# A change to a kernel

A Trainium2 kernel in raw Bass. Each change is traced through the code before it is run; then its result is given, and at the end why.

## The inputs

From the reference program:

~~~python
D_MODEL = 2048
BATCH = 1
SEQ = 256
DEPTH = 1
DEC_BATCH = 8
DEC_SEQ = 4
PAST_LEN = 256
PAGE_SIZE = 128
D_MIX = D_MODEL
CONV_CH = D_MIX // 2
CONV_W = 31
N_HEADS = 8
HEAD_DIM = (D_MIX - CONV_CH) // N_HEADS
ATT_W = N_HEADS * HEAD_DIM
ROT_DIM = HEAD_DIM // 4
ROPE_THETA = 500000.0
WINDOWS = (128, 512, 2048)
DILATIONS = (1, 4, 16)
Q_BLOCK = 128
WIN_MAX = max(WINDOWS)
ATT_SCALE = HEAD_DIM ** -0.5
IN_COLS = 2 * CONV_CH + 3 * ATT_W
N_ADA = 6
PEER_HEADS = 8
PEER_NKEYS = 128
PEER_DK = 128
PEER_TOPK = 16
N_EXPERTS = PEER_NKEYS * PEER_NKEYS
TOK_BLOCK = 128
EPS = 1e-6
kernel_name = 'hymba_conformer_dilated_peer_decode_step'
_drawn_inputs = setup_inputs
def setup_inputs(seed: int = 0) -> dict:
    key = jax.random.key(seed)
    ks = jax.random.split(key, 24)
    def nrm(k, shape, scale):
        return jax.random.normal(k, shape, jnp.float32) * scale
    lw = min(WIN_MAX, PAST_LEN)
    return {
        'x_prompt': nrm(ks[0], (BATCH, SEQ, D_MODEL), 1.0),
        'x_sample': nrm(ks[1], (DEC_BATCH, DEC_SEQ, D_MODEL), 1.0),
        'cache_k': nrm(ks[2], (DEPTH, DEC_BATCH, lw, N_HEADS, HEAD_DIM), 1.0),
        'cache_v': nrm(ks[3], (DEPTH, DEC_BATCH, lw, N_HEADS, HEAD_DIM), 1.0),
        'state_conv': nrm(ks[4], (DEPTH, DEC_BATCH, CONV_W - 1, CONV_CH), 0.5),
        'c_prompt': nrm(ks[5], (BATCH, D_MODEL), 1.0),
        'c_sample': nrm(ks[6], (DEC_BATCH, D_MODEL), 1.0),
        'w_ada': nrm(ks[7], (DEPTH, D_MODEL, N_ADA * D_MODEL), 0.1 * D_MODEL ** -0.5),
        'b_ada': nrm(ks[8], (DEPTH, N_ADA * D_MODEL), 0.01),
        'norm1_g': 1.0 + nrm(ks[9], (DEPTH, D_MODEL), 0.02),
        'w_in': nrm(ks[10], (DEPTH, D_MODEL, IN_COLS), D_MODEL ** -0.5),
        'conv_w': nrm(ks[11], (DEPTH, CONV_W, CONV_CH), CONV_W ** -0.5),
        'conv_b': nrm(ks[12], (DEPTH, CONV_CH), 0.01),
        'conv_ln_g': 1.0 + nrm(ks[13], (DEPTH, CONV_CH), 0.02),
        'conv_ln_b': nrm(ks[14], (DEPTH, CONV_CH), 0.01),
        'attn_out_g': 1.0 + nrm(ks[15], (DEPTH, N_HEADS, HEAD_DIM), 0.02),
        'w_out': nrm(ks[16], (DEPTH, D_MIX, D_MODEL), D_MIX ** -0.5),
        'norm2_g': 1.0 + nrm(ks[17], (DEPTH, D_MODEL), 0.02),
        'peer_wq': nrm(ks[18], (DEPTH, D_MODEL, PEER_HEADS * 2 * PEER_DK), D_MODEL ** -0.5),
        'peer_keys': nrm(ks[19], (DEPTH, PEER_HEADS, 2, PEER_NKEYS, PEER_DK), PEER_DK ** -0.5),
        'peer_u': nrm(ks[20], (DEPTH, N_EXPERTS, D_MODEL), D_MODEL ** -0.5),
        'peer_v': nrm(ks[21], (DEPTH, N_EXPERTS, D_MODEL), PEER_HEADS ** -0.5),
        'final_g': 1.0 + nrm(ks[22], (D_MODEL,), 0.02),
    }
def setup_inputs(seed=0):
    import zlib
    import numpy as np
    out = dict(_drawn_inputs(seed))
    spreads = {}
    factors = {'conv_b': 3.907,
     'conv_ln_g': 25.892,
     'conv_ln_b': 52.957,
     'final_g': 22.194,
     'attn_out_g': 18.397,
     'norm2_g': 14.639}
    for name, (base, spread) in spreads.items():
        noise = np.random.default_rng([zlib.crc32(name.encode()), seed]).standard_normal(out[name].shape)
        drawn = base * np.exp(spread * noise) if base else spread * noise
        out[name] = jnp.asarray(drawn.astype(out[name].dtype))
    for name, factor in factors.items():
        out[name] = (out[name] * factor).astype(out[name].dtype)
    return out
~~~

## The kernel

This version passes the check below. Parts that the changes do not touch are left out, as marked.

~~~python
from contextlib import ExitStack
import concourse.bass as bass
from concourse import mybir
F32 = mybir.dt.float32
F32R = mybir.dt.float32r
U32 = mybir.dt.uint32
ALU = mybir.AluOpType
ACT = mybir.ActivationFunctionType
AX_X = mybir.AxisListType.X
P = 128
D = 2048
KC = D // P
SEQ = 256
DB, DS = 8, 4
TS = DB * DS
T = SEQ + TS
NC = 1 + DB
PAST = 256
CONV_W = 31
HIST = CONV_W - 1
CT = 8
GW_P = HIST + SEQ
GW_S = HIST + DS
GW = GW_P + DB * GW_S
H = 8
E = 128
# ... lines 27 to 29 left out
N_ADA = 6
TOPK = 16
NK = 128
HALF = NK // 2
TB = 32
TBLKS = T // TB
CHUNK = 4
CHUNKS = HALF // CHUNK
NEG = -3.0e38
UNIT = 1024
TOK_TILES = ((0, 128), (128, 128), (256, 32))
ADA_TILES = N_ADA * D // 512
ADA_FIRST = 8
ADA_MIXER = 12
Q_GLU = 2 * ADA_FIRST
Q_QKV = Q_GLU + CT
Q_ADA_MIXER = Q_QKV + 12
Q_OUT = Q_ADA_MIXER + 2 * ADA_MIXER
Q_ADA_LAST = Q_OUT + KC // 2
Q_WQ = Q_ADA_LAST + 2 * (ADA_TILES - ADA_FIRST - ADA_MIXER)
Q_PEER = Q_WQ + KC // 2
# ... lines 51 to 58 stand in the diff
V_CW = 80
V_ADA = V_CW + CT * CONV_W
V_N = V_ADA + N_ADA * KC
# ... lines 62 to 66 left out
def layer_kernel(nc, xT_d, cT_d, glu0_d, w_ada_d, w_in_d, w_out_d, w_q_d, keys_d, u_d, v_d, ck_d, cv_d,
# ... lines 68 to 71 left out
    def at(name, shape, dt, offset):
        return nc.alloc_sbuf_tensor_at(name, shape, dt, offset=offset)
# ... lines 74 to 81 left out
    hi = [sb(f"hi{s}", [P, UNIT], F32R) for s in range(4)]
    lo = [sb(f"lo{s}", [P, UNIT], F32R) for s in range(4)]
    act_hi_at = base[0]
# ... lines 85 to 89 left out
    mods = sb("mods", [P, N_ADA * KC, NC])
# ... lines 91 to 93 left out
    m_a1 = sb("m_a1", [P, KC, NC])
    m_a2 = sb("m_a2", [P, KC, NC])
    m_g2 = sb("m_g2", [P, KC, NC])
    m_g5 = sb("m_g5", [P, KC, NC])
    tmp_s = sb("tmp_s", [P, 2, TS])
    small = sb("small", [P, 64])
    cT = sb("cT", [P, KC, NC])
    c_split = sb("c_split", [P, KC, 2 * NC], F32R)
    ada_row = [sb(f"ada_row{b}", [2 * NC, 512]) for b in range(2)]
    zone = base[0]
    glu = at("glu", [P, CT, GW], F32, zone)
    cache = [at(f"cache{s}", [P, UNIT], F32, zone + 4096 * s) for s in range(4)]
    conv_y = at("conv_y", [P, CT, T], F32, zone + 17920)
    qkvT = at("qkvT", [P, 3 * H, T], F32, zone + 27136)
    v_tok = at("v_tok", [P, 3, H * E], F32, zone + 54784)
# ... lines 109 to 123 stand in the diff
    qpT = at("qpT", [P, KC, T], F32, zone)
    s_tm = at("s_tm", [P, 2 * H, NK], F32, zone + 18432)
    s_work = at("s_work", [P, 2 * H, NK], F32, zone + 45568)
# ... lines 127 to 155 left out
    ident, ones = consts[:, K_ID:K_ID + P], consts[:, K_ONE:K_ONE + P]
    iota = consts[:, K_IOTA:K_IOTA + NK]
    with ExitStack() as ctx:
        def sem(name):
            return ctx.enter_context(nc.semaphore(name))
        zb = ctx.enter_context(nc.psum_tensor("zb", [P, 4, 512], F32))
        vb = ctx.enter_context(nc.psum_tensor("vb", [P, 4, 512], F32))
        raw_in = [sem(f"raw_in{s}") for s in range(4)]
        cache_in = [sem(f"cache_in{s}") for s in range(4)]
        hi_ready = sem("hi_ready")
        lo_ready = sem("lo_ready")
        unit_used = sem("unit_used")
# ... lines 168 to 177 left out
        row_copied = sem("row_copied")
        row_turned = sem("row_turned")
        mods_ready = sem("mods_ready")
# ... lines 181 to 194 left out
        conv_done = sem("conv_done")
        prod_step = sem("prod_step")
        conv_s_done = sem("conv_s_done")
        hist_out = sem("hist_out")
# ... lines 199 to 203 left out
        ln_sqsum = sem("ln_sqsum")
# ... lines 205 to 208 left out
        cache_used = sem("cache_used")
        score_ready = sem("score_ready")
        masked = sem("masked")
        neg_max = sem("neg_max")
        exp_done = sem("exp_done")
# ... lines 214 to 221 stand in the diff
        o_sum = sem("o_sum")
        o_normed = sem("o_normed")
        x1_step = sem("x1_step")
# ... lines 225 to 257 left out
        def load(sp, q, s, dst_src):
            sp.wait_ge(lo_ready, 4 * q + s + 1)
            sp.dma_start(raw[s][:, :] if dst_src[0] is None else dst_src[0], dst_src[1]).then_inc(raw_in[s], 16)
        def split_hi(act, q, s):
            act.wait_ge(raw_in[s], 16 * q + 16)
            act.wait_ge(unit_used, 4 * q + s + 1)
            act.activation(hi[s][:, :], raw[s][:, :], ACT.Copy).then_inc(hi_ready, 1)
        def split_lo(dve, q, s):
            dve.wait_ge(hi_ready, 4 * q + s + 1)
            dve.tensor_tensor(lo[s][:, :], raw[s][:, :], hi[s][:, :].bitcast(F32), ALU.subtract) \
                .then_inc(lo_ready, 1)
        def project(pe, q, parity, tile=None):
            for s in range(4):
# ... lines 271 to 273 left out
                pe.wait_ge(lo_ready, 4 * q + s + 5)
# ... lines 275 to 280 left out
                last.then_inc(unit_used, 1)
# ... lines 282 to 317 left out
        def _(pool):
            pool.wait_ge(vecs_in, 16)
            pool.wait_ge(mods_ready, ADA_FIRST + 2)
            with pool.Fori(0, CT) as ct:
# ... lines 322 to 325 left out
                taps = bass.AP(taps.tensor, taps.offset, [list(taps.ap[0]), [0, DB], [0, DS], [1, CONV_W]])
                out = prod[:, :, :].rearrange("p (b s) w -> p b s w", b=DB)
                pool.tensor_tensor(out, window, taps, ALU.mult).then_inc(prod_step, 1)
                for k, n in enumerate((16, 8, 4, 2)):
# ... lines 330 to 334 left out
                pool.tensor_tensor(conv_y[:, bass.ds(ct, 1), SEQ:T].rearrange("p c t -> p t c"), prod[:, :, 0:1],
                                   prod[:, :, 1:2], ALU.add).then_inc(conv_s_done, 1)
                pool.wait_ge(conv_s_done, ct + 1)
            pool.dma_start(convp_out, glu[:, :, SEQ:GW_P]).then_inc(hist_out, 16)
            for ct in range(CT):
                src = glu[:, ct, GW_P:GW].rearrange("p (b w) -> p b w", b=DB)[:, :, DS:GW_S]
                pool.dma_start(convs_out[:, ct], src).then_inc(hist_out, 16)
            pool.wait_ge(qkv_evac, KV_PAIRS)
# ... lines 343 to 348 stand in the diff
            pool.dma_start(spill_d, xT[:, :, :].rearrange("p k t -> p (k t)")).then_inc(spilled, 16)
            for b in range(2):
                pool.wait_ge(g2_out[b], 16 * ((TBLKS + 1 - b) // 2))
            pool.memset(acc[:, :, :], 0.0).then_inc(acc_zero, 1)
            with pool.Fori(0, CHUNKS) as c:
# ... lines 354 to 366 left out
        def _(act):
            def quad_hi(q):
                for s in range(4):
                    split_hi(act, q, s)
            eps = consts[:, K_EPS:K_EPS + 1]
            def root(total, n, ready, k):
                act.wait_ge(ready, k)
                act.activation(rs[:, :], total, ACT.Sqrt, bias=eps, scale=1.0 / n).then_inc(root_ready, 1)
            for dst, src, arrived in ((cT[:, :, :], cT_d, c_in), (xT[:, :, :], xT_d, x_in),
                                      (consts[:, :], consts_d, consts_in), (vecs[:, :], vecs_d, vecs_in),
                                      (glu[:, :, :], glu0_d, glu0_in), (masks[:, :], masks_d, masks_in)):
                act.dma_start(dst, src).then_inc(arrived, 16)
            act.sem_inc(z_free, 4)
            act.sem_inc(row_copied, 2)
# ... lines 381 to 383 left out
            act.activation(cT[:, :, :], cT[:, :, :], ACT.Silu).then_inc(silu_done, 1)
            act.wait_ge(x_in, 16)
            act.activation(sq[:, :, :], xT[:, :, :], ACT.Square).then_inc(sq_ready, 1)
# ... lines 387 to 400 stand in the diff
            with act.Fori(0, CT // 2) as m:
                for b in range(2):
                    j = 2 * m + b
                    quad_hi(Q_GLU + 1 + j)
                    act.wait_ge(glu_ready, j + 1)
                    act.activation(sig[:, :], zb[:, 2 * b + 1, 0:T], ACT.Sigmoid).then_inc(sig_ready, 1)
            with act.Fori(0, 2) as m:
                for k in range(6):
                    j = 6 * m + k
                    quad_hi(Q_QKV + 1 + j)
                    pair = zb[:, 2 * (k % 2):2 * (k % 2) + 2, 0:T]
                    act.activation(qkvT[:, bass.ds(2 * j, 2), :], pair, ACT.Copy).then_inc(qkv_evac, 1)
            act.wait_ge(rope_done, 5)
            for g in range(6):
                n = TOK_TILES[g // 2][1]
                act.wait_ge(v_turned, g + 1)
                act.activation(v_tok[0:n, g // 2, 512 * (g % 2):512 * (g % 2) + 512], vb[0:n, g % 4, :], ACT.Copy) \
                    .then_inc(v_copied, 1)
# ... lines 419 to 437 stand in the diff
                for lo_c, hi_c, c in JOB_COLS[sample]:
# ... lines 439 to 464 stand in the diff
                                   vb[:, 3, 256:384].rearrange("p (h t) -> p h t", h=4), ACT.Copy) \
# ... lines 466 to 471 stand in the diff
            act.activation(sq_head[:, 0:4, :], zb[:, :, 0:T], ACT.Sqrt, bias=eps, scale=1.0 / E)
            act.activation(sq_head[:, 4:8, :], vb[:, :, 0:T], ACT.Sqrt, bias=eps, scale=1.0 / E) \
                .then_inc(root_ready, 1)
            act.wait_ge(ln_z, 1)
            for ct in range(CT):
# ... lines 477 to 481 left out
            act.activation(act_hi[:, 0:CT, :], conv_y[:, :, :], ACT.Copy).then_inc(h_hi, 1)
            act.wait_ge(o_normed, 1)
            act.activation(act_hi[:, CT:KC, :], oT, ACT.Copy).then_inc(h_hi, 1)
            with act.Fori(0, KC // 2) as j:
                quad_hi(Q_OUT + 1 + j)
# ... lines 487 to 495 stand in the diff
            with act.Fori(0, KC // 4) as m:
                for b in range(2):
                    quad_hi(Q_WQ + 1 + 2 * m + b)
                    act.activation(qpT[:, bass.ds(4 * m + 2 * b, 2), :], zb[:, 2 * b:2 * b + 2, 0:T], ACT.Copy) \
                        .then_inc(qp_copied, 1)
            def score_copy(tt):
# ... lines 502 to 505 left out
                act.activation(s_tm[0:n, :, :].rearrange("p (b k) d -> p b (k d)", b=4), vb[0:n, :, :], ACT.Copy) \
# ... lines 507 to 512 left out
            for tt, (t0, n) in enumerate(TOK_TILES):
# ... lines 514 to 520 left out
            def gate_block(blk, b, first):
                if not first:
                    act.wait_ge(g2_out[b], 8 * blk - 8 * b)
                for k in range(4):
# ... lines 525 to 527 left out
                    for half, out in enumerate((G[:, :, bass.ds(blk, 1), :, 8 * k:8 * k + 8]
                                                .rearrange("p c b e t -> p t (c b) e"),
                                                stage[b][:, :, :, 8 * k:8 * k + 8].rearrange("p c e t -> p t c e"))):
                        src = rows[:, :, HALF * half:HALF * (half + 1)].rearrange("p t (c e) -> p t c e", e=CHUNK)
# ... lines 532 to 543 left out
            def gelu(pair, b):
                act.wait_ge(w_ready, pair + 1)
                act.activation(gl[b][:, :, :], zb[:, 2 * b:2 * b + 2, 0:T], ACT.Gelu).then_inc(gelu_done, 1)
# ... lines 547 to 552 left out
            with act.Fori(0, (PAIRS - 2) // 2) as m:
# ... lines 554 to 558 left out
            root(zb[:, 0, 0:T], D, stat_ready, 3)
        @block.tensor
        def _(pe):
            pe.sem_inc(unit_used, 4)
            pe.sem_inc(row_turned, 2)
            pe.sem_inc(g_ready, 2)
            def channel_sum(out, src, chunks, done):
                for k in range(chunks):
                    last = pe.matmul(out, ones, src[:, k, :], start=(k == 0), stop=(k == chunks - 1))
                last.then_inc(done, 1)
            pe.wait_ge(consts_in, 16)
            pe.wait_ge(sq_ready, 1)
# ... lines 571 to 588 stand in the diff
                    at_c = 64 * b + NC * c
# ... lines 590 to 598 stand in the diff
                    project(pe, Q_GLU + 2 * m + b, b, 2 * (2 * m + b))
            with pe.Fori(0, 6) as m:
                for b in range(2):
                    project(pe, Q_QKV + 2 * m + b, b, 2 * CT + 2 * (2 * m + b))
            pe.wait_ge(masks_in, 16)
            with pe.Fori(0, 4) as i:
                pe.wait_ge(qkv_evac, 2 * i + 2)
                pe.wait_ge(rope_done, i + 1)
                for t in range(4):
                    last = pe.matmul(vb[:, t, 0:T], masks[0:ROT, M_PERM:M_PERM + P],
                                     qkvT[0:ROT, 4 * i + t, :], start=True, stop=True)
# ... lines 610 to 612 left out
            for g in range(6):
# ... lines 614 to 616 left out
                for h in range(4):
                    last = pe.transpose(vb[0:n, g % 4, P * h:P * h + P],
                                        qkvT[:, 2 * H + 4 * (g % 2) + h, t0:t0 + n], ident)
                last.then_inc(v_turned, 1)
# ... lines 621 to 658 stand in the diff
                if n:
                    pe.wait_ge(pT_ready, n)
                pe.transpose(vb[:, 2, 0:128], ex[n % 2][:, 0:128], ident)
                pe.transpose(vb[:, 2, 128:256], ex[n % 2][:, 128:256], ident)
                if sample:
                    last = pe.transpose(vb[0:TS, 2, 256:384], ex[n % 2][:, 256:288], ident)
# ... lines 665 to 709 stand in the diff
                bank = (zb if h < 4 else vb)[:, h % 4, 0:T]
                last = pe.matmul(bank, ones, sq_at[:, h, :], start=True, stop=True)
            last.then_inc(o_sum, 1)
            pe.wait_ge(h_split, 2)
            with pe.Fori(0, KC // 4) as m:
                for b in range(2):
# ... lines 716 to 724 stand in the diff
                for b in range(2):
                    project(pe, Q_WQ + 2 * m + b, b, 2 * (CT + 12 + KC // 2) + 2 * (2 * m + b))
            def key_scores(tt):
# ... lines 728 to 730 left out
                for hp in range(2 * H):
                    last = pe.matmul(vb[0:n, hp // 4, P * (hp % 4):P * (hp % 4) + P], qpT[:, hp, t0:t0 + n],
# ... lines 733 to 737 left out
            for tt, (t0, n) in enumerate(TOK_TILES):
# ... lines 739 to 754 left out
            def mix_experts(i, b, q):
                pe.wait_ge(w_ready, i + 3)
                for s in range(4):
                    pe.wait_ge(lo_ready, 4 * q + s + 5)
# ... lines 759 to 769 left out
                    last.then_inc(unit_used, 1)
# ... lines 771 to 785 left out
        def _(dve):
# ... lines 787 to 792 left out
            def quad_lo(q):
                for s in range(4):
                    split_lo(dve, q, s)
# ... lines 796 to 802 left out
            def modulate(op, by):
                mark(dve.tensor_tensor(hF[:, :, 0:SEQ], hF[:, :, 0:SEQ], by[:, :, 0:1].to_broadcast([P, KC, SEQ]), op))
                view = hF[:, :, SEQ:T].rearrange("p k (b s) -> p k b s", b=DB)
                return dve.tensor_tensor(view, view, by[:, :, 1:NC].unsqueeze(3).to_broadcast([P, KC, DB, DS]), op)
            def part_lo(k0, k1, src):
                return dve.tensor_tensor(act_lo[:, k0:k1, :], src, act_hi[:, k0:k1, :].bitcast(F32), ALU.subtract)
            dve.sem_inc(lo_ready, 4)
            dve.sem_inc(mods_ready, 2)
# ... lines 811 to 816 left out
            dve.tensor_copy(c_split[:, :, 0:NC], cT[:, :, :]).then_inc(c_ready, 1)
            dve.wait_ge(c_ready, 1)
            dve.tensor_tensor(c_split[:, :, NC:2 * NC], cT[:, :, :], c_split[:, :, 0:NC].bitcast(F32), ALU.subtract) \
                .then_inc(c_ready, 1)
            dve.wait_ge(x_in, 16)
            inverse_rms(1)
# ... lines 823 to 839 stand in the diff
            def scale_rows(out, i, g):
                mark(dve.scalar_tensor_tensor(out[:, :, :], mod(i), 1.0,
                                              vecs[:, g:g + KC].unsqueeze(2).to_broadcast([P, KC, NC]),
# ... lines 843 to 853 left out
            with dve.Fori(0, CT // 2) as m:
                for b in range(2):
                    j = 2 * m + b
                    quad_lo(Q_GLU + 1 + j)
                    dve.wait_ge(sig_ready, j + 1)
                    row = glu[:, bass.ds(j, 1), :]
                    dve.tensor_tensor(row[:, :, HIST:GW_P], zb[:, 2 * b:2 * b + 1, 0:SEQ],
                                      sig[:, 0:SEQ].unsqueeze(1), ALU.mult).then_inc(z_half, 1)
# ... lines 862 to 867 left out
            dve.wait_ge(z_half, CT)
# ... lines 869 to 886 left out
            dve.wait_ge(conv_s_done, CT)
            dve.tensor_tensor(conv_y[:, :, SEQ:T], conv_y[:, :, SEQ:T],
                              vecs[:, V_CB:V_CB + CT].unsqueeze(2).to_broadcast([P, CT, TS]), ALU.add) \
                .then_inc(conv_done, 1)
            dve.wait_ge(masks_in, 16)
            cos, sin = (over(masks[0:ROT, c:c + T], 4) for c in (M_RC, M_RS))
            with dve.Fori(0, 4) as i:
                rows = qkvT[0:ROT, bass.ds(4 * i, 4), :]
                dve.wait_ge(rope_perm, i + 1)
                dve.tensor_tensor(r_t[:, :, :], vb[0:ROT, :, 0:T], sin, ALU.mult).then_inc(rope_step, 1)
# ... lines 897 to 904 left out
            def front(n):
                sample = JOBS[n][1]
# ... lines 907 to 909 left out
                dve.wait_ge(score_ready, n + 1)
                dve.scalar_tensor_tensor(sc[n % 2][:, 0:width], vb[:, n % 2, 0:width], SCALE,
                                         masks[:, neg:neg + width], ALU.mult, ALU.add).then_inc(masked, 1)
                dve.wait_ge(masked, n + 1)
# ... lines 914 to 917 left out
            def back(n):
                sample = JOBS[n][1]
                cnt = M_CS if sample else M_CP
                dve.wait_ge(exp_done, n + 1)
                for c0, c1, c in JOB_COLS[sample]:
                    col = small[:, 6 * n + c + 2:6 * n + c + 3]
                    mark(dve.tensor_tensor_reduce(ex[n % 2][:, c0:c1], ex[n % 2][:, c0:c1],
                                                  masks[:, cnt + c0:cnt + c1], 1.0, 0.0, ALU.mult, ALU.add, col))
                settle()
                for c0, c1, c in JOB_COLS[sample]:
                    mark(dve.reciprocal(small[:, 6 * n + c + 4:6 * n + c + 5], small[:, 6 * n + c + 2:6 * n + c + 3]))
                settle()
                for c0, c1, c in JOB_COLS[sample]:
                    last = dve.tensor_scalar(ex[n % 2][:, c0:c1], ex[n % 2][:, c0:c1],
                                             small[:, 6 * n + c + 4:6 * n + c + 5], None, ALU.mult)
                last.then_inc(prob_ready, 1)
# ... lines 934 to 945 stand in the diff
            dve.wait_ge(root_ready, 3)
            mark(dve.reciprocal(sq_head[:, :, :], sq_head[:, :, :]))
# ... lines 948 to 953 left out
            part_lo(0, CT, conv_y[:, :, :])
            dve.wait_ge(h_hi, 3)
            dve.wait_ge(o_normed, 1)
            part_lo(CT, KC, oT).then_inc(h_split, 1)
            with dve.Fori(0, KC // 4) as m:
                for b in range(2):
                    j = 2 * m + b
                    quad_lo(Q_OUT + 1 + j)
                    dve.wait_ge(unit_used, 4 * (Q_OUT + j) + 8)
                    for t in range(2):
                        gate = m_g2[:, bass.ds(2 * j + t, 1), 0]
                        x = xT[:, bass.ds(2 * j + t, 1), 0:SEQ]
                        dve.scalar_tensor_tensor(x, zb[:, 2 * b + t:2 * b + t + 1, 0:SEQ], gate, x, ALU.mult, ALU.add)
                    dve.wait_ge(x1_tile, j + 1)
                    for t in range(2):
                        gate = m_g2[:, bass.ds(2 * j + t, 1), 1:NC].rearrange("p k b -> p (k b)")
                        last = dve.tensor_tensor(tmp_s[:, t, :].rearrange("p (b s) -> p b s", b=DB),
                                                 zb[:, 2 * b + t, SEQ:T].rearrange("p (b s) -> p b s", b=DB),
                                                 gate.unsqueeze(2).to_broadcast([P, DB, DS]), ALU.mult)
# ... lines 973 to 975 left out
                    x = xT[:, bass.ds(2 * j, 2), SEQ:T]
# ... lines 977 to 979 left out
            inverse_rms(4)
            times_rms()
# ... lines 982 to 990 stand in the diff
            dve.wait_ge(mods_ready, ADA_TILES + 2)
            gate_rows(m_g5, 5)
            with dve.Fori(0, KC // 2) as j:
                quad_lo(Q_WQ + 1 + j)
                dve.wait_ge(qp_copied, j + 1)
                dve.sem_inc(z_free, 2)
            for tt, (t0, n) in enumerate(TOK_TILES):
# ... lines 998 to 1085 left out
            def add_sums(pair, q, s, q_next):
                for d in range(2):
                    if d == 0:
                        dve.wait_ge(vb_ready, 4 * pair + s + 1)
                    else:
                        if s and q_next is not None:
                            split_lo(dve, q_next, s - 1)
                        dve.wait_ge(unit_used, 4 * q + s + 5)
                    out = acc[:, 4 * s + 2 * d:4 * s + 2 * d + 2, :]
                    dve.tensor_tensor(out, out, vb[:, 2 * d:2 * d + 2, 0:T], ALU.add).then_inc(vb_free, 2)
# ... lines 1096 to 1132 left out
def kernel(**a):
# ... lines 1134 to 1152 left out
    for at, v in ((V_G1, a["norm1_g"]), (V_G2, a["norm2_g"]), (V_GF, a["final_g"]), (V_LNG, a["conv_ln_g"]),
                  (V_LNB, a["conv_ln_b"]), (V_CB, a["conv_b"]), (V_AG, a["attn_out_g"]), (V_ADA, a["b_ada"])):
# ... lines 1155 to 1161 left out
    consts[:2 * NC, K_SEL:K_SEL + NC] = np.tile(np.eye(NC), (2, 1))
# ... lines 1163 to 1172 left out
    sample = np.concatenate([patterns(PAST + s - np.arange(PAST)[None]),
# ... lines 1174 to 1206 left out
~~~

## The check

Each version is built for the chip and then run in the instruction-level simulator with its race detector on. The run must end, and the outputs must be finite and agree with the reference within bounds. A version can fail by a data race, a semaphore race, a deadlock, NaN or inf, wrong values, a read of memory that it has not written, or a refusal by the build. The simulator fills memory that was never written with NaN and refuses most reads of bytes that still belong to an earlier tile.

## Change 1, to the kernel above

~~~diff
--- before.py
+++ after.py
@@ -51,8 +51,11 @@
 PAIRS = NK // 2
 KV_PAIRS = 3 * H // 2
 G_GROUPS = T // 8
+ZB = TS + DS
 JOBS = [(0, 0), (1, 0), (2, 0), (3, 0), (0, 1), (4, 0), (5, 0), (6, 0), (7, 0), (1, 1)]
 ADA_BESIDE = (1, 1, 1, 2, 1, 1, 1, 1, 2, 1)
+def ada_steps(n):
+    return range(2 * sum(ADA_BESIDE[:n]), 2 * sum(ADA_BESIDE[:n + 1]))
 JOB_COLS = (((0, 128, 0), (128, 384, 1)), ((0, 288, 0),))
 V_G1, V_G2, V_GF = 0, 16, 32
 V_LNG, V_LNB, V_CB, V_AG = 48, 56, 64, 72
@@ -109,15 +112,17 @@
     sc = [at(f"sc{b}", [P, 384], F32, zone + 67072 + 1536 * b) for b in range(2)]
     ex = [at(f"ex{b}", [P, 384], F32, zone + 70144 + 1536 * b) for b in range(2)]
     pT = at("pT", [P, 384], F32, zone + 73216)
-    sT = at("sT", [P, 384], F32, zone + 74752)
+    o_row = at("o_row", [P, P], F32, zone + 74752)
     prod = at("prod", [P, TS, CONV_W], F32, zone + 67072)
     sig = at("sig", [P, T], F32, zone + 71040)
     masks = at("masks", [P, M_N], F32, zone + 76288)
+    zq = at("zq", [P, 4, DB * ZB], F32, zone + 84480)
     keysT = at("keysT", [P, 2 * H, NK], F32, zone + 78592)
     r_t = at("r_t", [ROT, 4, T], F32, zone + 54784)
     sq_head = at("sq_head", [P, H, T], F32, zone + 27136)
     sq = at("sq", [P, KC, T], F32, act_hi_at)
     sq_ln = at("sq_ln", [P, CT, T], F32, act_hi_at)
+    zp = at("zp", [P, 2 * 4, DB * ZB], F32, act_hi_at + 9216)
     sq_at = at("sq_at", [P, H, T], F32, act_hi_at + 18432 + 9216)
     hF = at("hF", [P, KC, T], F32, zone + 27136)
     oT = qkvT[:, 2 * H:3 * H, :]
@@ -214,8 +219,10 @@
         prob_ready = sem("prob_ready")
         prob_turned = sem("prob_turned")
         pT_ready = sem("pT_ready")
-        sT_ready = sem("sT_ready")
-        sT_copied = sem("sT_copied")
+        zero_ready = sem("zero_ready")
+        zq_ready = sem("zq_ready")
+        o_rows = sem("o_rows")
+        o_rows_copied = sem("o_rows_copied")
         o_ready = sem("o_ready")
         o_copied = sem("o_copied")
         o_sq = sem("o_sq")
@@ -343,6 +350,24 @@
             pool.dma_start(v_out, qkvT[:, 2 * H:3 * H, :]).then_inc(v_out_done, 16)
             pool.wait_ge(rope_done, 5)
             pool.dma_start(k_out, qkvT[:, H:2 * H, :]).then_inc(k_out_done, 16)
+            pool.wait_ge(unit_used, 4 * Q_ADA_MIXER + 4)
+            pool.memset(zq[:, :, :], 0.0).then_inc(zero_ready, 1)
+            pool.memset(zp[:, :, :], 0.0).then_inc(zero_ready, 1)
+            pool.wait_ge(conv_done, 1)
+            pool.wait_ge(hist_out, 16 * (1 + CT))
+            pool.wait_ge(zero_ready, 2)
+            for n in range(32):
+                if n in (4, 12):
+                    g = n // 8
+                    if g:
+                        pool.wait_ge(score_ready, 5)
+                    pool.tensor_copy(zq[:, :, :].rearrange("p h (b x) -> p h b x", x=ZB)[:, :, :, 0:DS],
+                                     qkvT[:, 4 * g:4 * g + 4, SEQ:T].rearrange("p h (b s) -> p h b s", b=DB)) \
+                        .then_inc(zq_ready, 1)
+                if n >= 4:
+                    pool.wait_ge(cache_used, n - 3)
+                src = (ck_d, cv_d)[n // 8 % 2][4 * (n // 16) + n % 8 // 2, n % 2]
+                pool.dma_start(cache[n % 4][:, :], src).then_inc(cache_in[n % 4], 16)
             pool.wait_ge(prob_ready, len(JOBS))
             pool.dma_start(keysT[:, :, :], keys_d).then_inc(keys_in, 16)
             pool.wait_ge(h_split, 3)
@@ -387,14 +412,16 @@
             act.wait_ge(consts_in, 16)
             root(vb[:, 2, 0:T], D, stat_ready, 1)
             quad_hi(0)
-            def ada_tile(q, n, b):
-                quad_hi(q + 1)
-                quad_hi(q + 2)
+            def ada_out(n, b):
                 act.wait_ge(row_turned, n + 1)
                 act.activation(ada_row[b][:, :], zb[0:2 * NC, b, :], ACT.Copy).then_inc(row_copied, 1)
-            with act.Fori(0, ADA_FIRST // 2) as m:
-                for b in range(2):
-                    ada_tile(2 * (2 * m + b), 2 * m + b, b)
+            def ada_tiles(q0, n0, count):
+                with act.Fori(0, count // 2) as m:
+                    for b in range(2):
+                        quad_hi(q0 + 4 * m + 2 * b + 1)
+                        quad_hi(q0 + 4 * m + 2 * b + 2)
+                        ada_out(n0 + 2 * m + b, b)
+            ada_tiles(0, 0, ADA_FIRST)
             act.wait_ge(h_ready, 1)
             act.activation(act_hi[:, :, :], hF[:, :, :], ACT.Copy).then_inc(h_hi, 1)
             act.wait_ge(mods_ready, ADA_FIRST + 2)
@@ -419,19 +446,8 @@
             act.wait_ge(ln_centred, 1)
             act.activation(sq_ln[:, :, :], conv_y[:, :, :], ACT.Square).then_inc(ln_sq, 1)
             act.wait_ge(v_out_done, 16)
-            def load_cache(first, last):
-                for n in range(first, min(last, 32)):
-                    if n >= 4:
-                        act.wait_ge(cache_used, n - 3)
-                    src = (ck_d, cv_d)[n // 8 % 2][4 * (n // 16) + n % 8 // 2, n % 2]
-                    act.dma_start(cache[n % 4][:, :], src).then_inc(cache_in[n % 4], 16)
             def exps(n):
-                g, sample = JOBS[n]
-                if sample:
-                    load_cache(16 * g + 4, 16 * g + 12)
-                    act.wait_ge(sT_ready, g + 1)
-                    act.activation(sT[:, 0:256], zb[:, 2, 0:256], ACT.Copy)
-                    act.activation(sT[0:TS, 256:384], zb[0:TS, 2, 256:384], ACT.Copy).then_inc(sT_copied, 1)
+                sample = JOBS[n][1]
                 act.wait_ge(neg_max, n + 1)
                 if n >= 2:
                     act.wait_ge(prob_turned, n - 1)
@@ -439,26 +455,23 @@
                     last = act.activation(ex[n % 2][:, lo_c:hi_c], sc[n % 2][:, lo_c:hi_c], ACT.Exp,
                                           bias=small[:, 6 * n + c:6 * n + c + 1])
                 last.then_inc(exp_done, 1)
-            act.wait_ge(conv_done, 1)
-            act.wait_ge(hist_out, 16 * (1 + CT))
-            load_cache(0, 4)
-            exps(0)
-            root(zb[:, 1, 0:T], CT * P, ln_sqsum, 1)
-            for n, (g, sample) in enumerate(JOBS):
-                if n + 1 < len(JOBS):
-                    exps(n + 1)
-                for t in range(sum(ADA_BESIDE[:n]), sum(ADA_BESIDE[:n + 1])):
-                    ada_tile(Q_ADA_MIXER + 2 * t, ADA_FIRST + t, t % 2)
+            def probs_out(n):
+                sample = JOBS[n][1]
                 act.wait_ge(prob_turned, n + 1)
                 if n:
                     act.wait_ge(o_ready, n)
                 if sample:
-                    act.activation(pT[:, 0:256], vb[:, 2, 0:256], ACT.Copy)
+                    act.wait_ge(zero_ready, 2)
+                    act.activation(zp[:, :, :].rearrange("p h (b x) -> p h b x", x=ZB)[:, :, :, 0:DS],
+                                   vb[:, 2, 0:256].rearrange("p (h b s) -> p h b s", h=8, b=DB), ACT.Copy)
                     act.activation(pT[0:TS, 256:384], vb[0:TS, 2, 256:384], ACT.Copy).then_inc(pT_ready, 1)
                 else:
                     act.activation(pT[:, :], vb[:, 2, 0:384], ACT.Copy).then_inc(pT_ready, 1)
+            def attention_out(n):
+                g, sample = JOBS[n]
                 if sample:
-                    load_cache(16 * g + 12, 16 * g + 20)
+                    act.wait_ge(o_rows, g + 1)
+                    act.activation(o_row[:, :], vb[:, 3, 256:384], ACT.Copy).then_inc(o_rows_copied, 1)
                 act.wait_ge(o_ready, n + 1)
                 if sample:
                     act.activation(oT[:, 4 * g:4 * g + 4, SEQ:T],
@@ -466,6 +479,24 @@
                         .then_inc(o_copied, 1)
                 else:
                     act.activation(oT[:, g, 0:SEQ], vb[:, 3, 0:256], ACT.Copy).then_inc(o_copied, 1)
+            def ada_step(k):
+                quad_hi(Q_ADA_MIXER + k + 1)
+                if k % 2:
+                    ada_out(ADA_FIRST + k // 2, k // 2 % 2)
+            exps(0)
+            root(zb[:, 1, 0:T], CT * P, ln_sqsum, 1)
+            for n in range(len(JOBS)):
+                ada = ada_steps(n)
+                ada_step(ada[0])
+                probs_out(n)
+                ada_step(ada[1])
+                if n + 1 < len(JOBS):
+                    exps(n + 1)
+                for k in ada[2:3]:
+                    ada_step(k)
+                attention_out(n)
+                for k in ada[3:4]:
+                    ada_step(k)
             act.wait_ge(o_copied, len(JOBS))
             act.activation(sq_at[:, :, :], oT, ACT.Square).then_inc(o_sq, 1)
             act.wait_ge(o_sum, 1)
@@ -487,9 +518,7 @@
             act.wait_ge(x1_tile, KC // 2 + 1)
             act.activation(sq[:, :, :], xT[:, :, :], ACT.Square).then_inc(sq_ready, 1)
             root(vb[:, 0, 0:T], D, stat_ready, 2)
-            with act.Fori(0, (ADA_TILES - ADA_FIRST - ADA_MIXER) // 2) as m:
-                for b in range(2):
-                    ada_tile(Q_ADA_LAST + 2 * (2 * m + b), ADA_FIRST + ADA_MIXER + 2 * m + b, b)
+            ada_tiles(Q_ADA_LAST, ADA_FIRST + ADA_MIXER, ADA_TILES - ADA_FIRST - ADA_MIXER)
             act.wait_ge(h_ready, 2)
             act.activation(act_hi[:, :, :], hF[:, :, :], ACT.Copy).then_inc(h_hi, 1)
             act.wait_ge(h_split, 3)
@@ -571,18 +600,20 @@
             channel_sum(vb[:, 2, 0:T], sq, KC, stat_ready)
             pe.wait_ge(c_ready, 2)
             sel = consts[0:2 * NC, K_SEL:K_SEL + NC]
-            def ada_tile(q, n, b):
-                pe.wait_ge(row_copied, n + 1)
-                for k in range(8):
-                    s = k % 4
-                    pe.wait_ge(lo_ready, 4 * q + k + 5)
+            def ada_quad(q, n, b, part):
+                if part == 0:
+                    pe.wait_ge(row_copied, n + 1)
+                for s in range(4):
+                    k = 4 * part + s
+                    pe.wait_ge(lo_ready, 4 * q + s + 5)
                     for j in range(2):
-                        first, final = k == 0 and j == 0, k == 7 and j == 1
                         c = c_split[:, 2 * k + j, :]
-                        pe.matmul(zb[0:2 * NC, b, :], c, hi[s][:, 512 * j:512 * j + 512], start=first, stop=False)
+                        pe.matmul(zb[0:2 * NC, b, :], c, hi[s][:, 512 * j:512 * j + 512],
+                                  start=(k == 0 and j == 0), stop=False)
                         last = pe.matmul(zb[0:2 * NC, b, :], c, lo[s][:, 512 * j:512 * j + 512],
-                                         start=False, stop=final)
+                                         start=False, stop=(k == 7 and j == 1))
                     last.then_inc(unit_used, 1)
+            def turn_row(n, b):
                 pe.wait_ge(row_copied, n + 3)
                 pe.wait_ge(mods_ready, n + 1)
                 for c in range(4):
@@ -590,9 +621,19 @@
                     last = pe.matmul(zb[:, 3, at_c:at_c + NC], ada_row[b][:, c * P:(c + 1) * P], sel,
                                      start=True, stop=True)
                 last.then_inc(row_turned, 1)
-            with pe.Fori(0, ADA_FIRST // 2) as m:
-                for b in range(2):
-                    ada_tile(2 * (2 * m + b), 2 * m + b, b)
+            def ada_tiles(q0, n0, count):
+                def tile(n, b, first):
+                    ada_quad(q0 + 2 * n, n0 + n, b, 0)
+                    if not first:
+                        turn_row(n0 + n - 1, 1 - b)
+                    ada_quad(q0 + 2 * n + 1, n0 + n, b, 1)
+                tile(0, 0, True)
+                with pe.Fori(0, count // 2 - 1) as m:
+                    tile(2 * m + 1, 1, False)
+                    tile(2 * m + 2, 0, False)
+                tile(count - 1, 1, False)
+                turn_row(n0 + count - 1, 1)
+            ada_tiles(0, 0, ADA_FIRST)
             pe.wait_ge(h_split, 1)
             with pe.Fori(0, CT // 2) as m:
                 for b in range(2):
@@ -621,38 +662,33 @@
             pe.wait_ge(conv_done, 1)
             channel_sum(zb[:, 0, 0:T], conv_y, CT, ln_sum)
             pe.wait_ge(v_copied, 6)
-            def scores(n):
+            def scores(n, part):
                 g, sample = JOBS[n]
+                if part == 0 and n >= 2:
+                    pe.wait_ge(masked, n - 1)
                 if not sample:
-                    if n >= 2:
-                        pe.wait_ge(masked, n - 1)
-                    q, k = qkvT[:, g, :], qkvT[:, H + g, :]
-                    pe.matmul(vb[:, n % 2, 0:128], q[:, 0:128], k[:, 0:128], start=True, stop=True)
-                    pe.matmul(vb[:, n % 2, 128:384], q[:, 128:256], k[:, 0:256], start=True, stop=True) \
-                        .then_inc(score_ready, 1)
+                    if part == 0:
+                        q, k = qkvT[:, g, :], qkvT[:, H + g, :]
+                        pe.matmul(vb[:, n % 2, 0:128], q[:, 0:128], k[:, 0:128], start=True, stop=True)
+                        pe.matmul(vb[:, n % 2, 128:384], q[:, 128:256], k[:, 0:256], start=True, stop=True) \
+                            .then_inc(score_ready, 1)
                     return
-                if g:
-                    pe.wait_ge(sT_copied, g)
-                for hb in range(8):
+                pe.wait_ge(zq_ready, g + 1)
+                for hb in range(4 * part, 4 * part + 4):
                     u = 16 * g + hb
                     pe.wait_ge(cache_in[u % 4], 16 * (u // 4) + 16)
-                    h, b0 = hb // 2, 4 * (hb % 2)
-                    for b in range(4):
-                        for c in range(2):
-                            col = 128 * c + TS * h + DS * (b0 + b)
-                            last = pe.matmul(zb[:, 2, col:col + DS], cache[u % 4][:, 256 * b + P * c:256 * b + P * c + P],
-                                             qkvT[:, 4 * g + h, SEQ + DS * (b0 + b):SEQ + DS * (b0 + b) + DS],
-                                             start=True, stop=True)
+                    h = hb // 2
+                    for j in range(4):
+                        b = 4 * (hb % 2) + j
+                        last = pe.matmul(vb[TS * h:TS * h + TS, n % 2, 0:PAST], zq[:, h, TS * b:TS * b + TS],
+                                         cache[u % 4][:, PAST * j:PAST * j + PAST],
+                                         start=(b == 0), stop=(b == DB - 1))
                     last.then_inc(cache_used, 1)
-                for h in range(4):
-                    last = pe.matmul(zb[0:TS, 2, 256 + TS * h:256 + TS * h + TS], qkvT[:, H + 4 * g + h, SEQ:T],
-                                     qkvT[:, 4 * g + h, SEQ:T], start=True, stop=True)
-                last.then_inc(sT_ready, 1)
-                pe.wait_ge(sT_copied, g + 1)
-                pe.wait_ge(masked, n - 1)
-                pe.transpose(vb[:, n % 2, 0:128], sT[:, 0:128], ident)
-                pe.transpose(vb[:, n % 2, 128:256], sT[:, 128:256], ident)
-                pe.transpose(vb[:, n % 2, 256:288], sT[0:TS, 256:384], ident[0:TS, 0:TS]).then_inc(score_ready, 1)
+                for h in range(2 * part, 2 * part + 2):
+                    last = pe.matmul(vb[TS * h:TS * h + TS, n % 2, PAST:PAST + TS], qkvT[:, 4 * g + h, SEQ:T],
+                                     qkvT[:, H + 4 * g + h, SEQ:T], start=True, stop=True)
+                if part:
+                    last.then_inc(score_ready, 1)
             def turn(n):
                 sample = JOBS[n][1]
                 pe.wait_ge(prob_ready, n + 1)
@@ -665,45 +701,62 @@
                 else:
                     last = pe.transpose(vb[:, 2, 256:384], ex[n % 2][:, 256:384], ident)
                 last.then_inc(prob_turned, 1)
-            def mix_values(n):
+            def mix_values(n, part):
                 g, sample = JOBS[n]
-                pe.wait_ge(pT_ready, n + 1)
-                if n:
-                    pe.wait_ge(o_copied, n)
+                if part == 0:
+                    pe.wait_ge(pT_ready, n + 1)
+                    if n:
+                        pe.wait_ge(o_copied, n)
                 if not sample:
-                    v = v_tok[:, :, P * g:P * g + P]
-                    pe.matmul(vb[:, 3, 0:256], v[:, 0, :], pT[:, 0:256], start=True, stop=False)
-                    pe.matmul(vb[:, 3, 128:256], v[:, 1, :], pT[:, 256:384], start=False, stop=True) \
-                        .then_inc(o_ready, 1)
+                    if part == 0:
+                        v = v_tok[:, :, P * g:P * g + P]
+                        pe.matmul(vb[:, 3, 0:256], v[:, 0, :], pT[:, 0:256], start=True, stop=False)
+                        pe.matmul(vb[:, 3, 128:256], v[:, 1, :], pT[:, 256:384], start=False, stop=True) \
+                            .then_inc(o_ready, 1)
                     return
-                for h in range(4):
-                    out = 256 + TS * h
+                for h in range(2 * part, 2 * part + 2):
+                    out = vb[TS * h:TS * h + TS, 3, 256:384]
                     for bh in range(2):
                         u = 16 * g + 8 + 2 * h + bh
                         pe.wait_ge(cache_in[u % 4], 16 * (u // 4) + 16)
-                        for b in range(4):
-                            at_b = DS * (4 * bh + b)
+                        for j in range(4):
+                            b = 4 * bh + j
                             for c in range(2):
-                                col = 128 * c + TS * h + at_b
-                                last = pe.matmul(vb[:, 3, out + at_b:out + at_b + DS],
-                                                 cache[u % 4][:, 512 * c + P * b:512 * c + P * b + P],
-                                                 pT[:, col:col + DS], start=(bh == 0 and b == 0 and c == 0),
-                                                 stop=False)
+                                last = pe.matmul(out, zp[:, 4 * c + h, TS * b:TS * b + TS],
+                                                 cache[u % 4][:, 512 * c + P * j:512 * c + P * j + P],
+                                                 start=(b == 0 and c == 0), stop=False)
                         last.then_inc(cache_used, 1)
-                    last = pe.matmul(vb[:, 3, out:out + TS], v_tok[0:TS, 2, P * (4 * g + h):P * (4 * g + h) + P],
-                                     pT[0:TS, 256 + TS * h:256 + TS * h + TS], start=False, stop=True)
-                last.then_inc(o_ready, 1)
-            scores(0)
+                    last = pe.matmul(out, pT[0:TS, 256 + TS * h:256 + TS * h + TS],
+                                     v_tok[0:TS, 2, P * (4 * g + h):P * (4 * g + h) + P], start=False, stop=True)
+                if part:
+                    last.then_inc(o_rows, 1)
+                    pe.wait_ge(o_rows_copied, g + 1)
+                    pe.transpose(vb[:, 3, 256:384], o_row[:, :], ident).then_inc(o_ready, 1)
+            def ada_step(k):
+                t = k // 2
+                ada_quad(Q_ADA_MIXER + k, ADA_FIRST + t, t % 2, k % 2)
+                if k and k % 2 == 0:
+                    turn_row(ADA_FIRST + t - 1, (t - 1) % 2)
+            scores(0, 0)
             pe.wait_ge(ln_sq, 1)
             channel_sum(zb[:, 1, 0:T], sq_ln, CT, ln_sqsum)
             pe.wait_ge(root_ready, 2)
             for n in range(len(JOBS)):
-                if n + 1 < len(JOBS):
-                    scores(n + 1)
-                for t in range(sum(ADA_BESIDE[:n]), sum(ADA_BESIDE[:n + 1])):
-                    ada_tile(Q_ADA_MIXER + 2 * t, ADA_FIRST + t, t % 2)
+                ada, more = ada_steps(n), n + 1 < len(JOBS)
+                if more:
+                    scores(n + 1, 0)
+                ada_step(ada[0])
+                if more:
+                    scores(n + 1, 1)
                 turn(n)
-                mix_values(n)
+                ada_step(ada[1])
+                mix_values(n, 0)
+                for k in ada[2:3]:
+                    ada_step(k)
+                mix_values(n, 1)
+                for k in ada[3:4]:
+                    ada_step(k)
+            turn_row(ADA_FIRST + ADA_MIXER - 1, 1)
             pe.wait_ge(o_sq, 1)
             pe.wait_ge(mods_ready, ADA_FIRST + ADA_MIXER + 2)
             for h in range(H):
@@ -716,9 +769,7 @@
                     project(pe, Q_OUT + 2 * m + b, b, 2 * (CT + 12) + 2 * (2 * m + b))
             pe.wait_ge(sq_ready, 2)
             channel_sum(vb[:, 0, 0:T], sq, KC, stat_ready)
-            with pe.Fori(0, (ADA_TILES - ADA_FIRST - ADA_MIXER) // 2) as m:
-                for b in range(2):
-                    ada_tile(Q_ADA_LAST + 2 * (2 * m + b), ADA_FIRST + ADA_MIXER + 2 * m + b, b)
+            ada_tiles(Q_ADA_LAST, ADA_FIRST + ADA_MIXER, ADA_TILES - ADA_FIRST - ADA_MIXER)
             pe.wait_ge(h_split, 3)
             pe.wait_ge(mods_ready, ADA_TILES + 2)
             with pe.Fori(0, KC // 4) as m:
@@ -823,17 +874,25 @@
             times_rms()
             quad_lo(0)
             dve.wait_ge(vecs_in, 16)
-            def ada_tile(q, n, b):
-                quad_lo(q + 1)
-                quad_lo(q + 2)
+            def take_mods(n, b):
                 dve.wait_ge(row_turned, n + 3)
                 dve.tensor_tensor(mods[:, bass.ds(4 * n, 4), :],
                                   zb[:, 3, 64 * b:64 * b + 4 * NC].rearrange("p (c r) -> p c r", c=4),
                                   vecs[:, bass.ds(V_ADA + 4 * n, 4)].unsqueeze(2).to_broadcast([P, 4, NC]),
                                   ALU.add).then_inc(mods_ready, 1)
-            with dve.Fori(0, ADA_FIRST // 2) as m:
-                for b in range(2):
-                    ada_tile(2 * (2 * m + b), 2 * m + b, b)
+            def ada_tiles(q0, n0, count):
+                def tile(n, b, first):
+                    quad_lo(q0 + 2 * n + 1)
+                    if not first:
+                        take_mods(n0 + n - 1, 1 - b)
+                    quad_lo(q0 + 2 * n + 2)
+                tile(0, 0, True)
+                with dve.Fori(0, count // 2 - 1) as m:
+                    tile(2 * m + 1, 1, False)
+                    tile(2 * m + 2, 0, False)
+                tile(count - 1, 1, False)
+                take_mods(n0 + count - 1, 1)
+            ada_tiles(0, 0, ADA_FIRST)
             dve.wait_ge(mods_ready, ADA_FIRST + 2)
             def mod(i):
                 return mods[:, KC * i:KC * i + KC, :]
@@ -934,12 +993,20 @@
             front(0)
             inverse_rms(2)
             dve.tensor_tensor(conv_y[:, :, :], conv_y[:, :, :], over(rs[:, :], CT), ALU.mult).then_inc(ln_z, 1)
+            def ada_step(k):
+                quad_lo(Q_ADA_MIXER + k + 1)
+                if k and k % 2 == 0:
+                    take_mods(ADA_FIRST + k // 2 - 1, (k // 2 - 1) % 2)
             for n in range(len(JOBS)):
+                ada = ada_steps(n)
+                ada_step(ada[0])
+                back(n)
+                ada_step(ada[1])
                 if n + 1 < len(JOBS):
                     front(n + 1)
-                back(n)
-                for t in range(sum(ADA_BESIDE[:n]), sum(ADA_BESIDE[:n + 1])):
-                    ada_tile(Q_ADA_MIXER + 2 * t, ADA_FIRST + t, t % 2)
+                for k in ada[2:4]:
+                    ada_step(k)
+            take_mods(ADA_FIRST + ADA_MIXER - 1, 1)
             dve.wait_ge(mods_ready, ADA_FIRST + ADA_MIXER + 2)
             scale_rows(m_a2, 4, V_G2)
             gate_rows(m_g2, 2)
@@ -982,9 +1049,7 @@
             mark(modulate(ALU.mult, m_a2))
             settle()
             modulate(ALU.add, mod(3)).then_inc(h_ready, 1)
-            with dve.Fori(0, (ADA_TILES - ADA_FIRST - ADA_MIXER) // 2) as m:
-                for b in range(2):
-                    ada_tile(Q_ADA_LAST + 2 * (2 * m + b), ADA_FIRST + ADA_MIXER + 2 * m + b, b)
+            ada_tiles(Q_ADA_LAST, ADA_FIRST + ADA_MIXER, ADA_TILES - ADA_FIRST - ADA_MIXER)
             dve.wait_ge(h_hi, 4)
             dve.wait_ge(h_ready, 2)
             part_lo(0, KC, hF[:, :, :]).then_inc(h_split, 1)
~~~

### Trace

1. Hunks in order.
- Constants: `ZB = 36`; `ada_steps(n)` lists the quad indices k of job n, 0..23 in all.
- SBUF: `sT` becomes `o_row`; new `zq` [P,4,288] at zone+84480, new `zp` [P,8,288] at act_hi_at+9216.
- Semaphores: `sT_ready`, `sT_copied` go; `zero_ready`, `zq_ready`, `o_rows`, `o_rows_copied` come.
- Pool: two memsets, two `zq` copies, the 32 cache loads.
- ACT: `ada_out`, `ada_tiles`; `load_cache` removed with its waits; `probs_out`, `attention_out`, new job loop.
- PE: `ada_quad`, `turn_row`, `ada_tiles`; sample scores go straight into `vb` bank n%2; `mix_values` writes rows of bank 3, then transposes; new job loop.
- DVE: `take_mods`, `ada_tiles`, new job loop.

2. Addresses. `zq` takes 4·288·4 = 4608 bytes, zone+84480..89088. `keysT` ends at 78592+8192 = 86784 and overlaps. Its load follows `pool.wait_ge(prob_ready, len(JOBS))`, which follows the scores of job 9, the last `zq` reader, so that overlap is ordered. `masks` starts at 76288; `M_N` and the zone size are left out. `zp` spans act_hi_at+9216..18432, above `sq_ln` (0..9216) and inside `act_hi`. The memset waits `unit_used >= 4*Q_ADA_MIXER+4` = 148: 4 initial plus 4 for each of quads 0..35, so the last QKV projection has finished reading `act_hi`. Later writes of `act_hi[:, CT:KC]` follow `o_normed`.

3. `ada_tiles` handshakes, first group. Tile n gives `row_copied` = n+3, `row_turned` = n+3, `mods_ready` = n+3. PE order: quad0, quad1, quad2 (waits `row_copied >= 2`, initial), `turn_row(0)` (waits 3), quad3. ACT: quad_hi(1), quad_hi(2), `ada_out(0,0)`. Has quad1 completed when `zb` bank 0 is read? quad_hi(2), s=3, waits `unit_used >= 12` = 4+4+4, the end of quad 1. `ada_out(n)` waits `row_turned >= n+1`, the turn of tile n-2, the last reader of `ada_row[b]`. quad_hi(3) follows `ada_out(0)`, and PE needs it only after the turn; no cycle. The Fori covers tiles 1..count-2, the tail covers count-1 (odd, b=1).

4. Is `zb` bank 3 shared between a turn and `take_mods`? `turn_row(t)` waits `mods_ready >= t+1`, only tile t-2, while `take_mods(t-1)` reads other columns of the same bank. The Trainium skill, "PSUM — Partial Sum Buffer", states that different columns of one bank and quadrant still collide. In `ada_tiles`, DVE runs take_mods(n-1), then quad_lo(2n+2); PE's turn_row(n) follows ada_quad(2n+2), which waits that `lo_ready`. In the mixer, take_mods(t-1) at k=2t precedes quad_lo(Q+2t+2), needed by ada_quad(k=2t+2), which precedes turn_row(t). The last turn follows ada_quad(23), fed by quad_lo(Q+23) at k=22, issued before take_mods(10); but turn_row(11) also waits `row_copied >= 22`, and ACT's `ada_out` at k=23 follows quad_hi(Q+24), with no wait on DVE's read. PE's mix_values(9,0) comes after ada_step(23) and `turn(9)` before it; DVE's `back(9)` follows take_mods(10) and raises `prob_ready` = 10, which `turn(9)` waits. That supplies a chain through a later DVE increment. For the tail of `ada_tiles`, turn_row(7) follows ada_quad(15), whose quad_lo(15) was issued before take_mods(6); the later quad_lo(16) is not awaited by PE. ACT's `ada_out(7)` follows quad_hi(16), which needs only `raw_in` and `unit_used`.

5. Following that gap. DVE tile(7): quad_lo(15), take_mods(6, 0), quad_lo(16). take_mods(6) waits `row_turned >= 9`, raised by turn_row(6), issued between PE's quad 14 and quad 15. turn_row(7,1) waits `row_copied >= 10` and `mods_ready >= 8` (tile 5). `row_copied` = 10 comes from `ada_out(7)` after quad_hi(16): s=3 waits `unit_used >= 68` and `raw_in[3]` for quad 16. That load waits `lo_ready >= 4*16+3+1` = 68, which is 4 initial plus quads 0..15: the end of quad_lo(15), before take_mods(6). So nothing orders the read of `zb[:, 3, 0:36]` against the write of `zb[:, 3, 64:100]`.

6. The same recount for step 4's middle tiles: tile(n+1) on PE runs ada_quad(2n+2), turn_row(n). DVE tile(n) runs quad_lo(2n+1), take_mods(n-1), quad_lo(2n+2), so those stand. Only the tail turns (tile 7, and tile 23 in the last group) lack the chain. The bytes are disjoint; the conflict is by bank. In time, take_mods(6) is one short instruction released by turn_row(6), while turn_row(7) comes a whole quad of 16 matmuls later. An actual overlap is improbable, but no semaphore excludes it. In the passing code turn(n) needed quad 2n+1, whose quad_lo ran in DVE's tile n... in tile n-1 came 2n-1 and 2n, in tile n came 2n+1 after take_mods(n-1), so the order held there.

7. Job loop, cycles. Job n on PE: scores(n+1,0), step a0, scores(n+1,1), turn(n), a1, mix. scores(n+1,0) waits `masked >= n`, from front(n-1), long done. DVE back(n) needs exps(n), issued by ACT in trip n-1 after front(n). ACT ada_step(a0) needs PE's quad a0, issued before turn(n). Consistent.

8. Cache ring. Pool: u=0..3 load; at n=4 the `zq` copy, then `cache_used >= 1`. PE scores(4,0) uses u=0..3, part 1 u=4..7, mix(4) u=8..15. At n=12 Pool waits `score_ready >= 5`, raised before any mix(4), and overwrites `zq` after its readers; the diagonal columns are rewritten, zeros stay. scores(9) waits `zq_ready >= 2`. `cache_used` counts in u order. The waits on `conv_done` and `hist_out` moved along with the loads. The `qkvT` copy follows `rope_done >= 5`.

9. Values. `zq[:, h, 32b:32b+32]` holds the query of batch b at 36b..36b+3, offset 4b in the window; the neighbours sit at offsets 4b-36 and 4b+36, which fall outside 0..31 for every b. Rows come out as (h,b,s). Each head uses its own quadrant 32h; `start` at b=0 opens it, and the later `start=True` at columns 256:288 comes after the group is finished. `zp` index 4c+h matches `(h b s)` over 256 columns. Output partition 96 is a listed tile position in the Trainium skill, "TensorE: Matmul & The Clock Gate".

10. Bank 3 of `vb`. mix waits `o_copied >= n`; the `o_row` copy waits `o_rows`; the transpose waits `o_rows_copied`; the final copy waits `o_ready`. `zp` is rewritten in job 9 after `o_ready >= 9`. Bank 2 keeps its `pT_ready` and `prob_turned` waits. The new scores write bank n%2 only after `masked >= n-1`.

11. Weighing. No cycle, wrong index or unwritten read appears. The one open place is `turn_row(7, 1)` writing `zb` bank 3 while `take_mods(6, 0)` may still read that bank: unordered by semaphores, on disjoint bytes, early in the run. If bank conflicts are judged by ordering, this is met first; if judged by bytes or real overlap, the version would pass. The forecast is the PSUM bank conflict.

Verdict before the run: it fails with a data race (chance of passing: 42 in 100).

### Result

The version failed with a data race.

~~~text
PsumBankConflict: PSUM bank conflict (core 0): PE WRITE(zb) and the earlier DVE READ(zb) both use PSUM bank 3, partitions 0-31, and nothing orders them: the earlier instruction is DVE instruction #75 and engine PE is only synchronized with DVE instructions through #74.
Prior Instruction I-6200 : DVE TensorTensor wait:S[row_turned]>=9 out=[dt.float32@mods_64_set+216:[[864, 128], [1, 36]]] in=[dt.float32@zb_set+1536:[[2048, 128], [1, 36]], dt.float32@vecs_65_set+352:[[424, 128], [1, 4], [0, 9]]] op=AluOpType.add  update:S[mods_ready]++1
Current Instruction I-2699 :  PE Matmult wait:S[mods_ready]>=8 out=[dt.float32@zb_set+1600:[[2048, 128], [1, 9]]] in=[dt.float32@consts_66_set+384:[[411, 18], [1, 9]], dt.float32@ada_row1_77_set:[[512, 18], [1, 128]]] start_tensor_calc=True stop_tensor_calc=True tile_size=(32, 128) tile_position=(0, 0) 
~~~

## Trying a fix

Step 5 found it. DVE #75 is `take_mods(6, 0)`, waiting `row_turned` >= 9; the PE write at zb+1600 is `turn_row(7, 1)`, whose `mods_ready` >= 8 reaches only DVE #74. A repair needs every turn to wait for the preceding tile's read, the last group included.

~~~diff
--- before.py
+++ after.py
@@ -616,5 +616,5 @@
             def turn_row(n, b):
                 pe.wait_ge(row_copied, n + 3)
-                pe.wait_ge(mods_ready, n + 1)
+                pe.wait_ge(mods_ready, n + 2)
                 for c in range(4):
                     at_c = 64 * b + NC * c
~~~

`mods_ready` starts at 2, so `n + 2` counts `take_mods(n - 1)` and orders its bank 3 read before turn n in all three groups. That read needs only turn n-1, which PE issues earlier, and the next increment needs turn n, so neither a cycle nor an overcount appears. The first turn passes on the initial 2. The main risk is a hidden fault in the mixer, such as the new `zq` and `zp` layout, which this run never reached. Chance of passing: 77 in 100.

The patched version passed the check.

The pass confirms that the wait cures the fault in both tails and that the mixer holds in the simulator; nothing was run on a chip. It gives up only the overlap of a tail turn with the preceding read; the other turns were ordered already, so "every turn" overstates the need for a new wait. "`mods_ready` >= 8 reaches only DVE #74" is false: it reaches `take_mods(5, 1)`, and #74 is likely the last subtract of `quad_lo(15)`. "needs only turn n-1" omits the subtracts ahead of it.

## Why change 1 failed

The rule comes from the Trainium skill, "PSUM — Partial Sum Buffer": two engines must not meet in one bank and quadrant, even on disjoint columns. Before the change DVE ran `quad_lo` of quad 2n+1 after tile n-1's read, and PE needed that quad before turn n. The change moved that read behind `quad_lo` of quad 2n+1, so in `ada_tiles` only PE's wait for quad 2n+2 ordered it, and the peeled last turn comes with no such wait. On a chip an overlap in time would raise a collision error and could corrupt the read; the 16 matmuls of quad 15 lie between turns 6 and 7, and at least the last four of them and ACT's copy of the row come after the last subtract that precedes the read, so it is likely rare (not run).

The trace in hindsight. Step 5 decided it: its counts (9, 8, 10, 68) recount correctly. Step 11 is false in "The one open place": there are two, as step 6 says, since `turn_row(23, 1)` waited 24 while `take_mods(22, 0)` raises 25. The patched version closes that one too, waiting 25. The result settles the doubt in step 11: the checker judges by bank and ordering, not by bytes. Step 2 rested on left-out lines (`M_N`, the zone size, the shape of `act_hi`), and step 5 on the unprinted caller of `load`.

To carry over. When a loop is re-pipelined and a tail call is peeled off, recount for that tail which semaphore orders a PE write into a PSUM bank against another engine's access to the same bank and quadrant, whichever columns each touches. An order that came indirectly from a wait on the next trip's input can be missing after the last trip.
